# mLSTM and memory-attention block with a seven-product feed-forward layer

A Trainium2 kernel in Tile, and a series of changes to it. Each change is traced through the code, then its result is given.

The kernel runs an mLSTM with memory attention, an output projection and a 4096-wide feed-forward layer over 1024 tokens held as two halves of 512. Each fp32 operand of `mm3` is split into a high and a low float32r part, and `mm3` issues three matmuls per block into banks of the eight-slot `ps` tag. The feed-forward layer combines 2x2 blocks in seven products per pair; sixteen pairs run in `ROW` order, six of them begun early while `other_half` prepares operands. Weights arrive by `nc.sync` DMA in `raw`, `xr` and `hraw` tiles, sums go to `sum` tiles and splits to `w` tiles, and each pair's result sits in one of two `qk` slots before it is stored to `hd`. Recorded tile accesses give the semaphores, slots are taken per tag in the code's order of first writes, and `keep_in_program_order` and `issue_after` fix issue order where it is wanted.

## The inputs

The reference program's inputs, by name, type and shape:

~~~text
x: float32 [1, 1024, 1024]
mem: float32 [1, 256, 1024]
positions: int32 [1, 1024]
mem_norm: float32 [1024]
w_mem_kv: float32 [1024, 512]
norm_mix0: float32 [1024]
w_in0: float32 [1024, 2568]
b_igate0: float32 [4]
b_fgate0: float32 [4]
w_conv0: float32 [4, 768]
w_hnorm0: float32 [4, 192]
w_out0: float32 [1024, 1024]
norm_ffn0: float32 [1024]
w_ff1_0: float32 [1024, 4096]
w_ff2_0: float32 [4096, 1024]
norm_mix1: float32 [1024]
w_in1: float32 [1024, 928]
w_qnorm1: float32 [384]
w_uq1: float32 [384, 1152]
w_kvnorm1: float32 [256]
w_ukv1: float32 [256, 1536]
w_out1: float32 [1024, 1024]
norm_ffn1: float32 [1024]
w_ff1_1: float32 [1024, 4096]
w_ff2_1: float32 [4096, 1024]
final_norm: float32 [1024]
~~~

## The kernel

This version passes the check below. Parts that the changes do not touch are left out, as marked.

~~~python
from contextlib import ExitStack, nullcontext
import concourse.bass as bass
import concourse.tile as tile
from concourse import mybir
from concourse.masks import make_identity
from concourse._compat import with_exitstack
F32 = mybir.dt.float32
F32R = mybir.dt.float32r
AF = mybir.ActivationFunctionType
ALU = mybir.AluOpType
AX = mybir.AxisListType
P = 128
D = 1024
KB = D // P
S = 1024
HT = 512
TPH = HT // P
NMEM = 256
H = 4
DK = 96
DV = 192
VA = DV + 2
VCOL = 2 * DV + 4
DFF = 4096
NPAIR = DFF // (2 * P)
NCH = NPAIR // 2
EPS = 1e-6
SQK = 0.25 * DK ** -0.5
SMEM = 64 ** -0.5
@with_exitstack
def trunk_kernel(ctx, tc, a, out):
    nc = tc.nc
    V, A, G, T = nc.vector, nc.scalar, nc.gpsimd, nc.tensor
    const = ctx.enter_context(tc.tile_pool(name="const", bufs=1))
    wpool = ctx.enter_context(tc.tile_pool(name="w", bufs=1))
    qkx = ctx.enter_context(tc.tile_pool(name="qkx", bufs=2))
    cm = ctx.enter_context(tc.tile_pool(name="cm", bufs=2))
    psum = ctx.enter_context(tc.tile_pool(name="ps", bufs=8, space=bass.MemoryType.PSUM))
    dram = ctx.enter_context(tc.tile_pool(name="dr", bufs=2, space=bass.MemoryType.DRAM))
    def ps(name):
        return psum.tile([P, 512], F32, tag="ps", name=name)
    small = const.tile([P, 4 * KB + 32], F32, name="small")
    nc.scalar.dma_start(small[:, :4 * KB + 24], a["cols"])
    ones = const.tile([P, P], F32, name="ones")
    V.memset(ones, 1.0)
    spare = const.tile([P, 1], F32, name="spare")
# ... lines 47 to 50 left out
    ident = const.tile([P, P], F32, name="ident")
    make_identity(nc, ident)
    tri = const.tile([P, P], F32, name="tri")
    G.affine_select(tri, ones, pattern=[[1, P]], compare_op=ALU.is_ge, fill=0.0,
                    base=0, channel_multiplier=-1)
    last = cm.tile([P, P], F32, name="last", bufs=1)
    G.affine_select(last, ones, pattern=[[0, P]], compare_op=ALU.is_ge, fill=0.0,
                    base=-(P - 1), channel_multiplier=1)
    ones_r = cm.tile([P, P], F32R, name="ones_r", bufs=1)
    V.tensor_copy(ones_r, ones)
    mhalf = const.tile([P, 16], F32, name="mhalf")
# ... lines 62 to 64 left out
    gbias = const.tile([P, 2 * H], F32, name="gbias")
    xa = const.tile([P, 2, KB, HT], F32R, name="xa")
    queue = []
    def first_part_of(dst, src):
        if queue:
            with tc.issue_after(queue.pop()):
                i = A.activation(dst, src, AF.Copy)
            queue.append(i.ins)
        else:
            A.activation(dst, src, AF.Copy)
    def load_w(src, n, name, pool=None, engine=G):
        raw = wpool.tile([P, 512], F32, tag="raw", name=f"r_{name}", bufs=4)
        nc.sync.dma_start(raw[:, :n], src)
        if pool:
            w = pool.tile([P, 2, 2, 512], F32R, tag="hb", name=f"w_{name}", bufs=10)
            w = w[:, :, 0]
        else:
            w = wpool.tile([P, 2, 512], F32R, tag="w", name=f"w_{name}", bufs=5)
        first_part_of(w[:, 0, :n], raw[:, :n])
        i = engine.tensor_tensor(w[:, 1, :n], raw[:, :n], w[:, 0, :n], ALU.subtract)
        if engine is V:
            tc.keep_in_program_order(i)
        return w
    def mm3(out, lh, ll, rh, rl, start, stop, goes_on=False, keep=lambda i: None):
        keep(T.matmul(out, lhsT=lh, rhs=rh, start=start, stop=False, skip_group_check=goes_on))
        keep(T.matmul(out, lhsT=lh, rhs=rl, start=False, stop=False, skip_group_check=goes_on))
        keep(T.matmul(out, lhsT=ll, rhs=rh, start=False, stop=stop, skip_group_check=goes_on))
    def split(hi, lo, src):
        A.activation(hi, src, AF.Copy)
        V.tensor_tensor(lo, src, hi, ALU.subtract)
    def split_scaled(hi, lo, src, col):
        A.activation(hi, src, AF.Copy, scale=col)
        V.scalar_tensor_tensor(lo, src, col, hi, ALU.mult, ALU.subtract)
    def add_square(acc, src, first, nm):
        n = src.shape[-1]
        if first:
            A.activation(acc[:, :n], src, AF.Square)
        else:
            sq = cm.tile([P, HT], F32, tag="tmp", name=f"sq_{nm}")
            A.activation(sq[:, :n], src, AF.Square)
            V.tensor_tensor(acc[:, :n], acc[:, :n], sq[:, :n], ALU.add)
    def rms(acc, n, nm, parts=None):
# ... lines 107 to 114 left out
        t = cm.tile([P, HT], F32, tag="tmp", name=f"rt_{nm}")
        V.transpose(t[:, :n], p[:, :n])
        c = cm.tile([P, 2, 16], F32, tag="rms_c", name=f"rc_{nm}")
# ... lines 118 to 120 left out
        r = cm.tile([P, HT], F32, tag="rms_r", name=f"rr_{nm}")
        V.transpose(r[:, :n], c[:, 1, :nb].unsqueeze(2).broadcast_to([P, nb, 32]))
        return r, c[:, 1, :]
    def fast_rms(sums, n, nm):
        nb = n // 32
        p = ps(f"ssq_{nm}")
        for i, (o, s) in enumerate(sums):
            st["sum_end"] = T.matmul(p[:, :n], lhsT=o, rhs=s, start=i == 0, stop=i == len(sums) - 1).ins
        t = cm.tile([P, HT], F32, tag="tmp", name=f"rt_{nm}")
        V.transpose(t[:, :n], p[:, :n])
        c = cm.tile([P, 88], F32, tag="rms_o", name=f"rc_{nm}")[:, :48].rearrange("p (i b) -> p i b", i=3)
        z, y, u = (c[:, i, :nb] for i in range(3))
        V.tensor_scalar(z, t[:, :n].rearrange("p (b i) -> p b i", i=32)[:, :, 0], 1.0 / D, EPS, ALU.mult, ALU.add)
        A.activation(y, z, AF.Ln)
        st["exp"] = A.activation(y, y, AF.Exp, scale=-0.5).ins
        V.scalar_tensor_tensor(u, y, -0.5, y, ALU.mult, ALU.mult)
        V.tensor_tensor(u, u, z, ALU.mult)
        V.scalar_tensor_tensor(y, u, 1.5, y, ALU.add, ALU.mult)
        r = cm.tile([P, HT], F32, tag="rms_r", name=f"rr_{nm}")
        V.transpose(r[:, :n], y.unsqueeze(2).broadcast_to([P, nb, 32]))
        return r
    def rms_cols(c, n, nm):
        nt = n // P
        r = cm.tile([P, TPH], F32, tag="rms_k", name=f"rk_{nm}")
        cv = c[:, :4 * nt].rearrange("p (t q) -> p t q", q=4)
        for q in range(4):
            V.tensor_copy(r[32 * q:32 * q + 32, :nt], cv[32 * q:32 * q + 32, :, q])
        return r
    x1d = dram.tile([2, P, KB, HT], F32, tag="x1d", name="x1d", bufs=1)
    hd = dram.tile([NPAIR, P, 7, HT], F32, tag="hd", name="hd", bufs=1)
    later = []
    def wait(n):
        for _ in range(n):
            yield
    def run(dense, side=(), every=1, finish=True):
        side = iter(side)
        for i, _ in enumerate(dense):
            if i % every == every - 1:
                next(side, None)
            if later:
                later.pop(0)()
        if finish:
            for _ in side:
                pass
    def seq(*gens):
        for g in gens:
            yield from g
    att = ExitStack()
    mem = att.enter_context(tc.tile_pool(name="mem", bufs=1))
    at = att.enter_context(tc.tile_pool(name="at", bufs=1))
    kbd = mem.tile([P, 2, 2, 2 * NMEM], F32R, name="kbd")
    vmem = mem.tile([P, 2, 2, 2, 3, 64], F32R, name="vmem")
    halo = at.tile([P, 6, 3], F32, name="halo")
    whn = at.tile([P, H * DV], F32, name="whn")
    st = {}
    def load_x(h, k):
        raw = wpool.tile([P, HT], F32, tag="xr", name=f"x{h}{k}", bufs=2)
        nc.sync.dma_start(raw, a["xT"][h, :, k])
        if h == 0 and k < 2:
            col = g_mix[:, k:k + 1]
            V.tensor_scalar(xa[:, 0, k], raw, col, None, ALU.mult)
            V.scalar_tensor_tensor(xa[:, 1, k], raw, col, xa[:, 0, k], ALU.mult, ALU.subtract)
        else:
            split_scaled(xa[:, 0, k], xa[:, 1, k], raw, g_mix[:, k:k + 1])
        return raw
    def conv(h, b, qk):
        d = b + b // 3
        raw = qk[:, d]
        acc = at.tile([P, HT], F32, tag="cacc", name=f"ca{h}{b}", bufs=2)
# ... lines 190 to 198 left out
        th = cm.tile([P, HT], F32, tag="tmp", name=f"ct{h}{b}")
# ... lines 200 to 203 left out
    def project_qk(h):
        qk = qkx.tile([P, 8, HT], F32, tag="qk", name=f"qk{h}")
        st["qk", h] = qk
        acc = cm.tile([P, HT], F32, tag="acc", name=f"acc{h}")
# ... lines 208 to 232 left out
    def project_v(h):
        gi = at.tile([P, H, TPH], F32, tag="gi", name=f"gi{h}")
        gf = at.tile([P, H, TPH], F32, tag="gf", name=f"gf{h}")
        vs = []
        for t in range(TPH):
            v = at.tile([P, H, VA], F32, tag="v", name=f"v{h}{t}", bufs=4)
# ... lines 239 to 259 left out
    def project_o(h, nxt=None):
        gs = [at.tile([P, H, DV], F32, tag="g", name=f"g{h}{t}", bufs=4) for t in range(TPH)]
        st["g", h] = gs
        after = []
        hr = at.tile([P, TPH], F32, tag="hr", name=f"hr{h}", bufs=2)
# ... lines 265 to 287 left out
    def project_qmem(h):
        qm = mem.tile([P, 2, 2, HT], F32R, tag="qm", name=f"qm{h}")
        st["qm", h] = qm
        for b in range(2):
# ... lines 292 to 300 left out
            t = at.tile([P, HT], F32, tag="cacc", name=f"qmt{h}{b}", bufs=2)
# ... lines 302 to 304 left out
    def memory_load():
        xm = qkx.tile([P, KB, 2, NMEM], F32R, tag="qk", name="xm")
        acc = cm.tile([P, HT], F32, tag="acc", name="accm")
        for k in range(KB):
            raw = wpool.tile([P, HT], F32, tag="xr", name=f"xm{k}", bufs=2)
            nc.sync.dma_start(raw[:, :NMEM], a["memT"][:, k])
            split_scaled(xm[:, k, 0], xm[:, k, 1], raw[:, :NMEM], g_mem[:, k:k + 1])
            add_square(acc, raw[:, :NMEM], k == 0, f"m{k}")
            yield
        st["xm"] = xm, acc
    def memory_kv():
        xm, acc = st["xm"]
        zero = at.tile([P, HT], F32, tag="cacc", name="zero", bufs=2)
# ... lines 318 to 332 left out
        for b, p in enumerate(pk):
            t = at.tile([P, HT], F32, tag="cacc", name=f"mkt{b}", bufs=2)
# ... lines 335 to 357 left out
        for t in range(2):
            s = at.tile([P, HT], F32, tag="cacc", name=f"mvt{t}", bufs=2)
# ... lines 360 to 364 left out
    def gates(h):
        n = H * TPH
        fl = lambda t: t.rearrange("p h c -> p (h c)")
        nt = lambda nm, bufs=1: at.tile([P, n], F32, tag=nm, name=f"{nm}{h}", bufs=bufs)
        f, ii = fl(st["gf", h]), fl(st["gi", h])
        e, u, l, a_c = nt("ge"), nt("gu"), nt("gl"), nt("ga", 2)
        bp, end = (at.tile([P, 2 * n], F32, tag=nm, name=f"{nm}{h}") for nm in ("gbp", "gend"))
# ... lines 372 to 378 left out
        V.scalar_tensor_tensor(l, f, 0.0, l, ALU.min, ALU.subtract)
        yield from wait(3)
        p = ps(f"gb{h}")
        T.matmul(p[:, 0:n], lhsT=tri, rhs=l, start=True, stop=True)
        V.tensor_copy(b_s, p[:, 0:n])
        V.tensor_tensor(a_c, ii, b_s, ALU.subtract)
        yield from wait(2)
        pt = ps(f"ga{h}")
        T.transpose(pt[:n, :P], in_=a_c, identity=ident)
        aT = cm.tile([P, HT], F32, tag="tmp", name=f"gaT{h}")[:n, :2 * P].rearrange("p (i j) -> p i j", i=2)
        V.tensor_copy(aT[:, 0], pt[:n, :P])
        V.tensor_tensor_scan(aT[:, 1], aT[:, 0], aT[:, 0], -3.0e38, ALU.max, ALU.max)
        pd = dram.tile([n, P], F32, tag="pd", name=f"pd{h}")
# ... lines 392 to 399 left out
        mp = at.tile([P, H, TPH + 1], F32, tag="mprev", name=f"mp{h}", bufs=2)
# ... lines 401 to 421 left out
    def mlstm_chunk(h, t):
# ... lines 423 to 426 left out
        m = at.tile([P, H, P], F32, tag="m", name=f"m{nm}", bufs=2)
# ... lines 428 to 430 left out
        w = at.tile([P, H, P], F32, tag="wt", name=f"wt{nm}", bufs=2)
# ... lines 432 to 441 left out
        for i in range(H):
            T.matmul(p_s[:, i * P:(i + 1) * P], lhsT=qk[:DK, 4 + i, tok], rhs=qk[:DK, i, tok], start=True, stop=True)
        V.scalar_tensor_tensor(w.rearrange("p h j -> p (h j)"), p_s, SQK, w.rearrange("p h j -> p (h j)"),
                               ALU.mult, ALU.mult)
        if c < 2 * TPH - 1:
            pk = ps(f"k{nm}")
            for i in range(H):
                T.transpose(pk[:, i * DK:(i + 1) * DK], in_=qk[:DK, 4 + i, tok], identity=ident[:DK, :DK])
            uk = at.tile([P, H, DK], F32, tag="uk", name=f"uk{nm}", bufs=2)
            V.tensor_tensor(uk, pk[:, :H * DK].rearrange("p (h d) -> p h d", d=DK),
                            gt["u"][:, :, t].unsqueeze(2).broadcast_to([P, H, DK]), ALU.mult)
        yield
        C = st.get("C")
# ... lines 455 to 460 left out
        if c < 2 * TPH - 1:
            pc = [ps(f"c{nm}{j}") for j in range(2)]
            C2 = at.tile([DK, H, VA], F32, tag="C", name=f"C{nm}", bufs=2)
# ... lines 464 to 473 left out
        y, g = at.tile([P, H * DV], F32, tag="y", name=f"y{nm}", bufs=4), st["g", h][t]
        st["y", h, t] = y
        sc = at.tile([P, 5, H], F32, tag="sc", name=f"sc{nm}", bufs=2)
# ... lines 477 to 493 left out
    def scores(h, t):
        c, tok, qm = h * TPH + t, slice(t * P, (t + 1) * P), st["qm", h]
        cst = at.tile([P, 3, H], F32, tag="cst", name=f"cst{c}", bufs=2)
        nmax, sm, rs = (cst[:, i] for i in range(3))
        prs = []
        for b in range(2):
# ... lines 500 to 505 left out
            pr = at.tile([P, 2, NMEM], F32, tag="pr", name=f"pr{c}{b}", bufs=2)
# ... lines 507 to 515 left out
    def transposes(h, t, prs, pT):
        for b in range(2):
            pt = ps(f"ct{h * TPH + t}{b}")
            for e in range(2):
                for mb in range(2):
                    j = 2 * e + mb
                    T.transpose(pt[:, j * P:(j + 1) * P], in_=prs[b][:, e, mb * P:(mb + 1) * P], identity=ident)
            tok = slice(t % 2 * P, t % 2 * P + P)
            split(pT[:, 4 * b:4 * b + 4, 0, tok], pT[:, 4 * b:4 * b + 4, 1, tok],
                  pt.rearrange("p (j t) -> p j t", t=P))
    def values(h, t, pT):
        po = ps(f"co{h * TPH + t}")
        for b in range(2):
            o = po[:, b * 2 * P:(b + 1) * 2 * P]
            for e in range(2):
                for mb in range(2):
                    v = [vmem[:, mb, i, b].rearrange("p a d -> p (a d)")[:, 64 * e:64 * e + P] for i in range(2)]
                    j = 4 * b + 2 * e + mb
                    mm3(o, v[0], v[1], pT[:, j, 0], pT[:, j, 1], j % 4 == 0, j % 4 == 3)
        tok = slice((t - 1) * P, (t + 1) * P)
        V.tensor_copy(st["ym", h][:, :, tok], po.rearrange("p (b t) -> p b t", b=2))
    def tiles(h):
        st["ym", h] = at.tile([P, 2, HT], F32, tag="ym", name=f"ym{h}", bufs=2)
        pT = qkx.tile([P, 2 * H, 2, 2 * P], F32R, tag="qk", name=f"pT{h}")
        prs = scores(h, 0)
        yield from wait(3 - h)
        for t in range(TPH):
            transposes(h, t, prs, pT)
            if t < TPH - 1:
                prs = scores(h, t + 1)
            yield from wait(2)
            if t % 2:
                yield from wait(1)
                values(h, t, pT)
    def transpose_y(h, k):
        if k < 6:
            p = ps(f"yt{h}{k}")
            for t in range(TPH):
                T.transpose(p[:, t * P:(t + 1) * P], in_=st["y", h, t][:, k * P:(k + 1) * P], identity=ident)
        else:
            p = st["ym", h][:, k - 6]
        split(xa[:, 0, k], xa[:, 1, k], p)
    def project_out(h, nxt=None):
        acc = cm.tile([P, HT], F32, tag="acc", name=f"facc{h}")
        st["facc", h] = acc
        for b in range(KB):
            res = wpool.tile([P, HT], F32, tag="xr", name=f"res{h}{b}", bufs=2)
            nc.sync.dma_start(res, a["xT"][h, :, b])
            p = ps(f"wo{h}{b}")
            for u in range(2):
                w = load_w(a["w_out"][b, u], 512, f"wo{h}{b}{u}")
                for kk in range(4):
                    k = 4 * u + kk
                    c = slice(kk * P, (kk + 1) * P)
                    mm3(p, w[:, 0, c], w[:, 1, c], xa[:, 0, k], xa[:, 1, k], k == 0, k == KB - 1)
                if b == KB - 1 and nxt:
                    for k in range(4 * u, 4 * u + 4):
                        nxt(k)
                if u == 0:
                    yield
            if b == 0:
                x1 = st["x1", h] = qkx.tile([P, KB, HT], F32, tag="qk", name=f"x1{h}")
            V.tensor_tensor(x1[:, b], p, res, ALU.add)
            if h and b == KB - 1:
                sq = st["last_sq"] = cm.tile([P, HT], F32, tag="tmp", name="sq_last")
                st["squared"] = A.activation(sq, x1[:, b], AF.Square).ins
            else:
                add_square(acc, x1[:, b], b == 0, f"f{h}{b}")
            if b % 2:
                nc.sync.dma_start(x1d[h, :, b - 1:b + 1], x1[:, b - 1:b + 1])
            yield
    chunks = lambda h: seq(*(mlstm_chunk(h, t) for t in range(TPH)))
    run(project_qk(0))
    nc.sync.dma_start(gbias, a["gbias"].partition_broadcast(P))
    nc.sync.dma_start(whn, a["whn"].partition_broadcast(P))
    run(project_v(0), memory_load())
    run(seq(memory_kv(), project_qmem(0)), seq(wait(4), gates(0)))
# ... lines 593 to 598 left out
    fp = ctx.enter_context(tc.tile_pool(name="ff", bufs=1))
    def right_tile(nm):
        return fp.tile([P, 2, 2, HT], F32R, tag="hb", name=nm, bufs=10)
# ... lines 602 to 604 left out
    ORDER = ("1", "2", "6", "5", "7", "4", "3")
    BEGUN = 6
    ROW = [0, 1, 6, 2, 7, 3, 8, 4, 9, 5, *range(10, NPAIR)]
    def w_parts(pool, srcs, nm, homes=None, on=None, both=None, on_v="36"):
        raw = {}
        def load(key):
            tag, bufs = ("xr", 2) if key == "22" else ("raw", 4)
            r = wpool.tile([P, 512], F32, tag=tag, name=f"r_{nm}{key}", bufs=bufs)
            nc.sync.dma_start(r, srcs[key])
            raw[key] = r
        if both is not None:
            r = pool.tile([P, 2, 512], F32, tag="hraw", name=f"r_{nm}", bufs=2)
            nc.sync.dma_start(r, both.rearrange("i p c -> p i c"))
            raw["11"], raw["21"] = r[:, 0], r[:, 1]
        for key in srcs:
            if key in raw:
                continue
            if not homes:
                load(key)
            elif key in homes:
                raw[key] = homes[key]
                nc.sync.dma_start(raw[key], srcs[key])
        sums, made = {}, {}
        def comb(key, x, y, op, t=None):
            t = pool.tile([P, 512], F32, tag="sum", name=f"{key}_{nm}", bufs=3) if t is None else t
            i = (on or G).tensor_tensor(t, x, y, op)
            if on:
                tc.keep_in_program_order(i)
            sums[key] = t
            return t
        def add_up():
            comb("S1", raw["21"], raw["22"], ALU.add)
            comb("S2", sums["S1"], raw["11"], ALU.subtract)
        if homes:
            add_up()
            comb("S3", raw["11"], raw["21"], ALU.subtract)
        def get(i):
            if i not in made:
                made[i] = make(i, on or lows)
            return made[i]
        lows = None
        def again(*keys):
            nonlocal lows
            lows = V
            for key in keys:
                load(key)
        get.again = again
        def make(i, lows):
# ... lines 653 to 655 left out
                src = raw["12"]
            elif i == "6":
                if "S2" not in sums:
                    add_up()
                src = sums["S2"]
            elif i == "5":
                src = sums["S1"]
            elif i == "7":
                src = sums.get("S3") or comb("S3", raw["11"], raw["21"], ALU.subtract)
            elif i == "4":
                src = raw["22"]
            else:
                src = comb("S4", raw["12"], sums["S2"], ALU.subtract, sums["S2"])
            w = wpool.tile([P, 2, 512], F32R, tag="w", name=f"w{i}_{nm}", bufs=5)
            first_part_of(w[:, 0], src)
            engine = lows or (V if i in on_v else G)
            low = engine.tensor_tensor(w[:, 1], src, w[:, 0], ALU.subtract)
            if lows:
                tc.keep_in_program_order(low)
            return w
        return get
    def pair_parts(p, homes=None, on=None):
        return w_parts(fp, {f"{i + 1}{j + 1}": a["w_ff1"][2 * p + i, j] for i in range(2) for j in range(2)},
                       f"a{p}", homes, on, a["w_ff1"][2 * p:2 * p + 2, 0] if p not in ROW[:3] else None,
                       "3645" if p < BEGUN else "36")
    x0, dense = st["x1", 0], project_out(1)
    hraw = [fp.tile([P, 2, HT], F32, tag="hraw", name=f"hs_{i}", bufs=2) for i in range(2)]
    for i, _ in enumerate(dense):
        if i == 4:
            r = rms(st["facc", 0], HT, "f0", [T2[0][:, i, 0] for i in range(2)])[0]
            tc.keep_in_program_order(A.preload_act_table_set("natural_log_exp_and_others"))
        if i >= 6 and i < 14:
            b = i - 6
            V.scalar_tensor_tensor(x0[:, b], x0[:, b], gain(b), r, ALU.mult, ALU.mult)
            t = (B11 if b < 4 else B21)[b % 4 // 2][:, :, b % 2]
            split(t[:, 0], t[:, 1], x0[:, b])
        if i == 8:
            a0 = pair_parts(0, {"21": hraw[1][:, 0], "22": hraw[1][:, 1], "11": hraw[0][:, 1]})
            a0.again()
    x1_ = st["x1", 1]
    def other_half():
        r = fast_rms([(ones, st["facc", 1]), (ones, st["last_sq"])], HT, "f1")
        keep = tc.keep_in_program_order
        def high(dst, b, src):
            A.activation(dst[b // 2][:, 0, b % 2], src, AF.Copy)
        def low(dst, b, src):
            keep(V.tensor_tensor(dst[b // 2][:, 1, b % 2], src, dst[b // 2][:, 0, b % 2], ALU.subtract))
        def norm(k):
            keep(V.scalar_tensor_tensor(x1_[:, k], x1_[:, k], gain(k), r, ALU.mult, ALU.mult))
        def t1(b):
            keep(V.tensor_tensor(x0[:, b], x1_[:, b], x0[:, b], ALU.subtract))
            high(T1, b, x0[:, b])
        norm(0)
# ... lines 709 to 713 left out
        for b in range(4):
# ... lines 715 to 718 left out
            yield
            keep(V.tensor_tensor(x0[:, b], x1_[:, b + 4], x0[:, b], ALU.subtract))
            high(T2, b, x0[:, b])
            yield
# ... lines 723 to 729 left out
        for b in range(4):
            keep(V.tensor_tensor(x1_[:, b], x1_[:, b + 4], x1_[:, b], ALU.subtract))
            high(T3, b, x1_[:, b])
            yield
# ... lines 734 to 738 left out
        for b in range(4):
            keep(V.tensor_tensor(x0[:, b + 4], x0[:, b + 4], x0[:, b], ALU.subtract))
            high(T4, b, x0[:, b + 4])
            high(B22, b, x1_[:, b + 4])
# ... lines 743 to 752 left out
    SLOT = {i: n for n, i in enumerate(ORDER)}
    def keep_order(i):
        tc.keep_in_program_order(i)
        st["last_product"] = i.ins
    def product1(bank, w, i, start):
        r = right[i]
        for k in range(4):
            c = slice(k * P, (k + 1) * P)
            mm3(bank, w[:, 0, c], w[:, 1, c], r[k // 2][:, 0, k % 2], r[k // 2][:, 1, k % 2],
                start and k == 0, k == 3, not start, keep_order)
    def relu_square(dst, src):
        A.activation(dst, src, AF.Relu)
        A.activation(dst, dst, AF.Square)
    class Pair:
        pass
    def early():
        pairs = [Pair() for _ in range(BEGUN)]
        units, steps = {}, None
        def unit(u):
            if u < 2 * BEGUN:
                units[u] = load_w(a["w_ff1"][u // 2 * 2, u % 2], 512, f"e{u}", engine=G if u < 5 else V)
            elif u - 2 * BEGUN < 3:
                a0("657"[u - 2 * BEGUN])
        def sum_up(o):
            tc.keep_in_program_order(V.tensor_tensor(o.s0, o.s0, o.Y, ALU.add))
# ... lines 778 to 782 left out
        for j in range(2 * BEGUN):
            o = pairs[j // 2]
            if j % 2 == 0:
                o.p, o.X = j // 2, ps(f"fX{j // 2}")
                product1(o.X, units.pop(j), "1", True)
                if o.p:
                    tag = ("acc", "acc", "tmp", "tmp", "rms_r")[o.p - 1]
                    o.s0 = cm.tile([P, HT], F32, tag=tag, name=f"hs{o.p}")
                else:
                    o.s0 = hraw[0][:, 0]
                A.activation(o.s0, o.X, AF.Copy)
            else:
                o.Y = ps(f"fY{o.p}")
                if j == 1:
                    steps = other_half()
                    next(steps)
                    with tc.issue_after(st["sum_end"]):
                        product1(o.Y, units.pop(j), "2", True)
                else:
                    product1(o.Y, units.pop(j), "2", True)
            n = 4
            if j:
                unit(j + 4)
                n -= 1
            if j >= 2 and j % 2 == 0:
                sum_up(pairs[j // 2 - 1])
                n -= 1
# ... lines 810 to 813 left out
    def first_part(p):
        o = begun.get(p) or Pair()
        o.w = pair_parts(p, on=V if p == 1 else None) if p else a0
        if p not in begun:
            o.p, o.X, o.Y, o.Z = p, ps(f"fX{p}"), None, None
            product1(o.X, o.w("1"), "1", True)
        if p == 0:
            o.s = [None, hraw[0][:, 1], hraw[1][:, 0]]
        elif p == 1:
            o.s = [None, hraw[1][:, 1], cm.tile([P, HT], F32, tag="rms_r", name="hs_1")]
        elif p == ROW[2]:
            o.s = [hraw[0][:, 0], None, None]
        else:
            home(o)
        if p in begun:
            o.s[0] = o.s0
        else:
            A.activation(o.s[0], o.X, AF.Copy)
        return o
    def home(o):
        o.h = qkx.tile([P, 7, HT], F32, tag="qk", name=f"hq{o.p}")
        o.s = [o.h[:, SLOT[i]] for i in "173"]
    def second_part(o):
        o.Y = ps(f"fY{o.p}")
        product1(o.Y, o.w("2"), "2", True)
        V.tensor_tensor(o.s[0], o.s[0], o.Y, ALU.add)
        if o.p != ROW[2]:
            relu_square(o.s[0], o.s[0])
    def third_part(o):
        product1(o.X, o.w("6"), "6", False)
        if o.p == ROW[2]:
            s0 = o.s[0]
            home(o)
            relu_square(o.s[0], s0)
        A.activation(o.s[1], o.X, AF.Copy)
    def product5(o):
        o.Z = ps(f"fZ{o.p}")
        product1(o.Z, o.w("5"), "5", True)
    def product7(o):
        product1(o.X, o.w("7"), "7", False)
        A.activation(o.s[2], o.X, AF.Copy)
    def sixth_part(o):
        if o.p < 2:
            o.h = qkx.tile([P, 7, HT], F32, tag="qk", name=f"hq{o.p}")
        else:
            product7(o)
        h22 = o.h[:, SLOT["3"]]
        V.tensor_tensor(h22, o.s[2], o.Z, ALU.add)
        if o.p in begun:
            relu_square(o.h[:, SLOT["1"]], o.s[0])
        relu_square(h22, h22)
        for n in (0, 6):
            nc.sync.dma_start(hd[o.p, :, n], o.h[:, n])
    def fourth_part(o):
        product1(o.X, o.w("4"), "4", False)
        h21 = o.h[:, SLOT["2"]]
        relu_square(h21, o.X)
        nc.sync.dma_start(hd[o.p, :, 1], o.h[:, 1])
    def fifth_part(o):
        product1(o.Z, o.w("3"), "3", False)
        h12 = o.h[:, SLOT["7"]]
        st["h12"] = V.tensor_tensor(h12, o.s[1], o.Z, ALU.add).ins
        relu_square(h12, h12)
        if o.p < NPAIR - 2:
            h11, h21, t2, t1, _, t4, h22 = (o.h[:, n] for n in range(7))
            V.tensor_tensor(t1, h12, h11, ALU.subtract)
            V.tensor_tensor(h12, h22, h12, ALU.subtract)
            V.tensor_tensor(t2, h22, t1, ALU.subtract)
            V.tensor_tensor(t4, h21, t2, ALU.subtract)
            nc.sync.dma_start(hd[o.p, :, 2:6], o.h[:, 2:6])
        else:
            nc.sync.dma_start(hd[o.p, :, 4], o.h[:, 4])
    begun, steps, sum_up = early()
    begun, old = {o.p: o for o in begun}, None
    def go_on(n):
        for _ in range(n):
            next(steps, None)
    for p in ROW:
        cur = first_part(p)
        if p == 0:
            cur.w.again("12", "22")
            third_part(cur)
            sum_up(begun[BEGUN - 1])
            go_on(4)
            product5(cur)
            go_on(2)
            product7(cur)
        elif p == 1:
            third_part(cur)
            go_on(1)
            product5(cur)
            go_on(3)
            product7(cur)
            go_on(4)
            sixth_part(old)
            fourth_part(old)
            first = old
        elif p in begun:
            third_part(cur)
            fourth_part(old)
            fifth_part(old)
            product5(cur)
            sixth_part(cur)
        else:
            if p == ROW[2]:
                go_on(4)
                sixth_part(old)
                fifth_part(first)
            fourth_part(old)
            second_part(cur)
            fifth_part(old)
            third_part(cur)
            product5(cur)
            sixth_part(cur)
        old = cur
    x1 = []
    def load_x1(h):
        x1.append(qkx.tile([P, KB, HT], F32, tag="qk", name=f"xo{h}"))
        for b in range(0, KB, 4):
            nc.sync.dma_start(x1[h][:, b:b + 2], x1d[h, :, b:b + 2])
        for b in range(2, KB, 4):
            st["x1_loaded", h] = nc.sync.dma_start(x1[h][:, b:b + 2], x1d[h, :, b:b + 2]).ins
    def right_parts(c, n):
        raw = fp.tile([P, 2, HT], F32, tag="hraw", name=f"hr{c}{n}", bufs=2)
        with tc.issue_after(st["x1_loaded", n > 3]) if c == 0 and n else nullcontext():
            nc.sync.dma_start(raw, hd[2 * c:2 * c + 2, :, n].rearrange("q p t -> p q t"))
        t = right_tile(f"hb{c}{n}")
        split(t[:, 0], t[:, 1], raw)
        return t
    def product2(banks, w, r, start):
        for e in range(2):
            for k in range(2):
                c = slice((2 * e + k) * P, (2 * e + k + 1) * P)
                mm3(banks[e], w[:, 0, c], w[:, 1, c], r[:, 0, k], r[:, 1, k], start and k == 0, k == 1, not start)
    def add_out(i, h, o, banks):
        for e in range(2):
            x = x1[h][:, 4 * i + o.ob + e]
            V.tensor_tensor(x, x, banks[e], ALU.add)
    def two(nm, o):
        return [ps(f"{nm}{o.c}{o.ob}{e}") for e in range(2)]
    def quarter_first(c, q, rights):
        o = Pair()
        o.c, o.ob, o.r = c, 2 * q, rights
        o.w = w_parts(fp, {f"{i + 1}{j + 1}": a["w_ff2"][c, q, i, j] for i in range(2) for j in range(2)}, f"b{c}{q}")
        o.X = two("gX", o)
        if "1" not in rights:
            rights["1"] = right_parts(c, SLOT["1"])
        product2(o.X, o.w("1"), rights["1"], True)
        return o
    def step(o, i):
        if i not in o.r:
            o.r[i] = right_parts(o.c, SLOT[i])
        if i == "2":
# ... lines 967 to 982 left out
        else:
            product2(o.Z, o.w(i), o.r[i], False)
            add_out(0, 1, o, o.Z)
    last_pair, old = old, None
    queue.clear()
    for c in range(NCH - 1):
        rights = {}
        for q in range(2):
            if c == 0 and q == 0:
                rights["1"] = right_parts(c, SLOT["1"])
                load_x1(0)
            cur = quarter_first(c, q, rights)
            if c == 0 and q == 0:
                fourth_part(last_pair)
                fifth_part(last_pair)
                load_x1(1)
                rights["2"] = right_parts(c, SLOT["2"])
                with tc.issue_after(st["h12"]):
                    add_out(0, 0, cur, cur.X)
                with tc.issue_after(st["last_product"]):
                    step(cur, "2")
            else:
                add_out(0, 0, cur, cur.X)
            if old:
                step(old, "4")
            if c or q:
                step(cur, "2")
            if old:
                step(old, "3")
            for i in ("6", "5", "7"):
                step(cur, i)
            old = cur
    step(old, "4")
    step(old, "3")
    def last_chunk():
        c = NCH - 1
# ... lines 1019 to 1021 left out
        for h, t0, n in ((0, 0, HT), (1, 0, HT // 2), (1, HT // 2, HT // 2)):
            tok = slice(t0, t0 + n)
            acc = cm.tile([P, HT], F32, tag="acc", name=f"oacc{h}{t0}")
            for b in range(KB):
                i, q, e = b // 4, b // 2 % 2, b % 2
                if t0 == 0 and e == 0:
                    for j in range(2):
                        ws[b, j] = load_w(a["w_ff2"][c, q, i, j], 512, f"f2{b}{j}{h}",
                                          fp if h and b > 3 else None)
                p = ps(f"f2{b}{h}{t0}")
                for j in range(2):
                    w = ws[b - e, j]
                    for k in range(2):
                        cc = slice((2 * e + k) * P, (2 * e + k + 1) * P)
                        mm3(p[:, :n], w[:, 0, cc], w[:, 1, cc], hs[j, h][:, 0, k, tok], hs[j, h][:, 1, k, tok],
                            j == 0 and k == 0, j == 1 and k == 1)
                x = x1[h][:, b, tok]
                V.tensor_tensor(x, x, p[:, :n], ALU.add)
                if b < KB - 2 or t0 == 0:
                    add_square(acc, x, b == 0, f"o{h}{t0}{b}")
                else:
                    sq = fp.tile([P, HT], F32, tag="sum", name=f"sq_o{h}{t0}{b}", bufs=3)
                    A.activation(sq[:, :n], x, AF.Square)
                    late.append(sq)
                if waiting and b == 3:
                    outs.append(finish(*waiting))
            while outs:
                outs.pop()()
            if not late:
                late = fp.tile([P, 2, 2, HT], F32R, tag="hb", name=f"sum_o{h}{t0}", bufs=10)[:, 0]
# ... lines 1052 to 1056 left out
        finish(*waiting)()
    def finish(h, t0, n, sums):
        tok = slice(t0, t0 + n)
        r = fast_rms(sums, n, f"o{h}{t0}")
        on_pool = {(0, 0): range(KB), (1, 0): (0, 1, 3, 4, 5, 7), (1, HT // 2): (3, 7)}[h, t0]
        def write():
            for b in range(KB):
                o = x1[h][:, b, tok]
                A.activation(o, o, AF.Copy, scale=g_fin[:, b:b + 1])
                (G if b in on_pool else V).tensor_tensor(o, o, r[:, :n], ALU.mult)
                if b % 2:
                    nc.sync.dma_start(out[h, :, b - 1:b + 1, tok], x1[h][:, b - 1:b + 1, tok])
        return write
    last_chunk()
def _lay_out(i):
    import numpy as np
    c = np.ascontiguousarray
    def halves(xT, n):
        return c(xT.reshape(KB, P, -1, n).transpose(2, 1, 0, 3))
    def blocks(w):
        n = w.shape[1] // P
        return c(w.reshape(2, 4, P, n, P).transpose(3, 0, 2, 1, 4).reshape(n, 2, P, 512))
    def cols(v):
        return v.reshape(KB, P).T
# ... lines 1081 to 1095 left out
    return {
# ... lines 1097 to 1108 left out
        "w_out": blocks(i["w_out0"]),
        "w_ff1": blocks(i["w_ff1_0"]),
        "w_ff2": c(i["w_ff2_0"].reshape(NCH, 2, 2, P, 2, 2, 2, P).transpose(0, 5, 4, 2, 3, 6, 1, 7)
                   .reshape(NCH, 2, 2, 2, P, 512)),
    }
def kernel(**inputs):
    import numpy as np
    import concourse.bacc as bacc
    from concourse.bass_utils import run_bass_kernel_spmd
    need = ["x", "mem", "mem_norm", "w_mem_kv", "norm_mix0", "w_in0", "b_igate0", "b_fgate0", "w_conv0",
            "w_hnorm0", "w_out0", "norm_ffn0", "w_ff1_0", "w_ff2_0", "final_norm"]
    arrays = _lay_out({k: np.asarray(inputs[k]) for k in need})
    nc = bacc.Bacc("TRN2", target_bir_lowering=False, num_devices=1)
    aps = {k: nc.dram_tensor(k, v.shape, mybir.dt.from_np(v.dtype), kind="ExternalInput").ap()
           for k, v in arrays.items()}
    out = nc.dram_tensor("out", (2, P, KB, HT), F32, kind="ExternalOutput").ap()
    with tile.TileContext(nc, schedule_with_timeline_sim=True) as tc:
        trunk_kernel(tc, aps, out)
    r = run_bass_kernel_spmd(nc, [arrays], core_ids=[0])
# ... lines 1128 to 1130 left out
~~~

## The check

Each version is built for the chip and then run in the instruction-level simulator with its race detector on. The run must end, and the outputs must be finite and agree with the reference within bounds. A version can fail by a data race (a PSUM bank conflict among them), a semaphore race, a deadlock, NaN or inf, wrong values, a read of memory that it has not written, or a refusal by the build. The simulator fills memory that was never written with NaN and refuses most reads of bytes that still belong to an earlier tile. Tile gives a tile its slot at its first write; tiles of one tag take their slots in the order in which the code first writes them, while other ready work may be reordered; a deadlock over slots is found when the kernel is built.

## Change 1, to the kernel above

~~~diff
--- before.py
+++ after.py
@@ -625,8 +625,8 @@
                 raw[key] = homes[key]
                 nc.sync.dma_start(raw[key], srcs[key])
         sums, made = {}, {}
-        def comb(key, x, y, op, t=None):
-            t = pool.tile([P, 512], F32, tag="sum", name=f"{key}_{nm}", bufs=3) if t is None else t
+        def comb(key, x, y, op):
+            t = pool.tile([P, 512], F32, tag="sum", name=f"{key}_{nm}", bufs=3)
             i = (on or G).tensor_tensor(t, x, y, op)
             if on:
                 tc.keep_in_program_order(i)
@@ -665,10 +665,10 @@
             elif i == "4":
                 src = raw["22"]
             else:
-                src = comb("S4", raw["12"], sums["S2"], ALU.subtract, sums["S2"])
+                src = comb("S4", raw["12"], sums["S2"], ALU.subtract)
             w = wpool.tile([P, 2, 512], F32R, tag="w", name=f"w{i}_{nm}", bufs=5)
-            first_part_of(w[:, 0], src)
-            engine = lows or (V if i in on_v else G)
+            A.activation(w[:, 0], src, AF.Copy)
+            engine = lows or (V if i in "36" else G)
             low = engine.tensor_tensor(w[:, 1], src, w[:, 0], ALU.subtract)
             if lows:
                 tc.keep_in_program_order(low)
@@ -676,8 +676,7 @@
         return get
     def pair_parts(p, homes=None, on=None):
         return w_parts(fp, {f"{i + 1}{j + 1}": a["w_ff1"][2 * p + i, j] for i in range(2) for j in range(2)},
-                       f"a{p}", homes, on, a["w_ff1"][2 * p:2 * p + 2, 0] if p not in ROW[:3] else None,
-                       "3645" if p < BEGUN else "36")
+                       f"a{p}", homes, on)
     x0, dense = st["x1", 0], project_out(1)
     hraw = [fp.tile([P, 2, HT], F32, tag="hraw", name=f"hs_{i}", bufs=2) for i in range(2)]
     for i, _ in enumerate(dense):
@@ -830,8 +829,10 @@
         else:
             A.activation(o.s[0], o.X, AF.Copy)
         return o
+    def result(o):
+        o.h = qkx.tile([P, 7, HT], F32, tag="qk", name=f"hq{o.p}")
     def home(o):
-        o.h = qkx.tile([P, 7, HT], F32, tag="qk", name=f"hq{o.p}")
+        result(o)
         o.s = [o.h[:, SLOT[i]] for i in "173"]
     def second_part(o):
         o.Y = ps(f"fY{o.p}")
@@ -853,9 +854,7 @@
         product1(o.X, o.w("7"), "7", False)
         A.activation(o.s[2], o.X, AF.Copy)
     def sixth_part(o):
-        if o.p < 2:
-            o.h = qkx.tile([P, 7, HT], F32, tag="qk", name=f"hq{o.p}")
-        else:
+        if o.p >= 2:
             product7(o)
         h22 = o.h[:, SLOT["3"]]
         V.tensor_tensor(h22, o.s[2], o.Z, ALU.add)
@@ -888,8 +887,15 @@
     def go_on(n):
         for _ in range(n):
             next(steps, None)
+    nxt = None
     for p in ROW:
-        cur = first_part(p)
+        if p == ROW[2]:
+            old.w("4")
+            go_on(4)
+            first.w("3")
+            old.w("3")
+            fifth_part(first)
+        cur, nxt = nxt or first_part(p), None
         if p == 0:
             cur.w.again("12", "22")
             third_part(cur)
@@ -897,16 +903,20 @@
             go_on(4)
             product5(cur)
             go_on(2)
+            nxt = first_part(1)
+            nxt.w("6")
             product7(cur)
         elif p == 1:
             third_part(cur)
             go_on(1)
             product5(cur)
+            old.w("4")
             go_on(3)
             product7(cur)
             go_on(4)
+            result(old)
+            fourth_part(old)
             sixth_part(old)
-            fourth_part(old)
             first = old
         elif p in begun:
             third_part(cur)
@@ -916,9 +926,8 @@
             sixth_part(cur)
         else:
             if p == ROW[2]:
-                go_on(4)
+                result(old)
                 sixth_part(old)
-                fifth_part(first)
             fourth_part(old)
             second_part(cur)
             fifth_part(old)
~~~

The change writes S4 to its own `sum` tile, replaces `first_part_of` and the `both` load in the pair weights, and makes pair 1's first part and several weight splits earlier. Two things are to be checked: whether `S4` finds one of three `sum` slots free when `fifth_part(old)` follows `third_part(cur)`, and whether the hoisted splits' `w`, `raw` and `xr` tiles get slots in the new order.

`ROW` puts pair 6, which is not begun, directly before begun pair 2, and `bufs=3` bounds the `sum` tag. Iteration 6 first writes S1, S2 and S3 of pair 6. S1 ends with split "5" and S3 with split "7"; S2 stays until `src = comb("S4", raw["12"], sums["S2"], ALU.subtract)` reads it. In iteration 2, `third_part(cur)` makes split "6", and `add_up()` gives both free slots to S1 and S2 of pair 2. `fifth_part(old)` then needs a slot for pair 6's S4 with 3 of 3 held.

S2 of pair 6 leaves only through that S4. S2 of pair 2 feeds pair 2's S4, a later `sum` tile. S1 of pair 2 leaves through split "5", whose `w` tile is first written after pair 6's "3" tile, which copies S4. No slot returns.

The hoisted tiles fit: 4 of 4 `raw` and 2 of 2 `xr` slots are held after `nxt = first_part(1)`, and all are read before pair 6 loads. At most 3 of 5 `w` tiles wait.

Verdict: it deadlocks.

Result: the version deadlocked.

~~~text
DeadlockException: Deadlock detected!
Tile r_a711_5075 (needed by I-5076, InstDMACopy from kernel.py::613) is waiting for a slot of tag 'raw' of pool 'w' (bufs=4); all of that tag's slots are held by r_a211_4962, r_a212_4964, r_a221_4966, r_a612_4817.
Tile S4_a6_5009 (needed by I-5010, InstTensorTensor from kernel.py::630) is waiting for a slot of tag 'sum' of pool 'ff' (bufs=3); all of that tag's slots are held by S1_a2_4971, S2_a2_4973, S2_a6_4902.
Tile r_a322_5228 (needed by I-5229, InstDMACopy from kernel.py::613) is waiting for a slot of tag 'xr' of pool 'w' (bufs=2); all of that tag's slots are held by r_a222_4968, r_a722_5081.
[cut]
~~~

## Change 2, to the kernel above

~~~diff
--- before.py
+++ after.py
@@ -907,18 +907,16 @@
             go_on(4)
             sixth_part(old)
             fourth_part(old)
-            first = old
+            go_on(4)
+            sixth_part(cur)
+            fifth_part(old)
         elif p in begun:
             third_part(cur)
             fourth_part(old)
+            product5(cur)
             fifth_part(old)
-            product5(cur)
             sixth_part(cur)
         else:
-            if p == ROW[2]:
-                go_on(4)
-                sixth_part(old)
-                fifth_part(first)
             fourth_part(old)
             second_part(cur)
             fifth_part(old)
@@ -932,11 +930,10 @@
         for b in range(0, KB, 4):
             nc.sync.dma_start(x1[h][:, b:b + 2], x1d[h, :, b:b + 2])
         for b in range(2, KB, 4):
-            st["x1_loaded", h] = nc.sync.dma_start(x1[h][:, b:b + 2], x1d[h, :, b:b + 2]).ins
+            nc.sync.dma_start(x1[h][:, b:b + 2], x1d[h, :, b:b + 2])
     def right_parts(c, n):
         raw = fp.tile([P, 2, HT], F32, tag="hraw", name=f"hr{c}{n}", bufs=2)
-        with tc.issue_after(st["x1_loaded", n > 3]) if c == 0 and n else nullcontext():
-            nc.sync.dma_start(raw, hd[2 * c:2 * c + 2, :, n].rearrange("q p t -> p q t"))
+        nc.sync.dma_start(raw, hd[2 * c:2 * c + 2, :, n].rearrange("q p t -> p q t"))
         t = right_tile(f"hb{c}{n}")
         split(t[:, 0], t[:, 1], raw)
         return t
~~~

The change finishes pair 0 and runs pair 1's `sixth_part` inside the `p == 1` branch, runs `product5(cur)` before `fifth_part(old)` for begun pairs, and drops the `x1_loaded` ordering from `right_parts`. Two things are to be checked: whether `hq1` can take a `qk` slot when `sixth_part(cur)` first writes it, and whether each `hr` load still follows the writes to its `hd` rows without `issue_after`.

Before `sixth_part(cur)`, `go_on` advances `other_half` by 4, 2, 1, 3, 4 and 4 steps, 18 in all, the count that the kernel makes before pair 1's `sixth_part`. Only `first_part(6)` moves behind it, and for `ROW[2]` that call makes no `qk` tile. The tag order stays the two `x1` tiles, `hq0`, `hq1`, `hq6`. With two slots, `hq0` and `hq1` follow the two `x1` tiles, and no `go_on` comes later to hold one. In the begun branch, `product5(cur)` at pair 2 brings the banks to at most X2 to X5, X6, Z6 and Z2, 7 of 8.

`hd` is a `dram.tile`, so its accesses are recorded. For pairs 0 and 1, `sixth_part` stores columns 0 and 6, `fourth_part` column 1, and `fifth_part` columns 2 to 5, all ahead of `right_parts(0, n)` in the code. Each load therefore waits for those stores' completion. The dropped edge pointed at loads of `x1d`; by the Trainium skill's DMA page, queue order does not order completion, so it guarded no `hd` byte.

Verdict: it passes the check.

Result: the version passed the check.

## Change 3, to the kernel above

~~~diff
--- before.py
+++ after.py
@@ -1,4 +1,4 @@
-from contextlib import ExitStack, nullcontext
+from contextlib import ExitStack
 import concourse.bass as bass
 import concourse.tile as tile
 from concourse import mybir
@@ -932,11 +932,10 @@
         for b in range(0, KB, 4):
             nc.sync.dma_start(x1[h][:, b:b + 2], x1d[h, :, b:b + 2])
         for b in range(2, KB, 4):
-            st["x1_loaded", h] = nc.sync.dma_start(x1[h][:, b:b + 2], x1d[h, :, b:b + 2]).ins
+            nc.sync.dma_start(x1[h][:, b:b + 2], x1d[h, :, b:b + 2])
     def right_parts(c, n):
         raw = fp.tile([P, 2, HT], F32, tag="hraw", name=f"hr{c}{n}", bufs=2)
-        with tc.issue_after(st["x1_loaded", n > 3]) if c == 0 and n else nullcontext():
-            nc.sync.dma_start(raw, hd[2 * c:2 * c + 2, :, n].rearrange("q p t -> p q t"))
+        nc.sync.dma_start(raw, hd[2 * c:2 * c + 2, :, n].rearrange("q p t -> p q t"))
         t = right_tile(f"hb{c}{n}")
         split(t[:, 0], t[:, 1], raw)
         return t
~~~

The change removes the `issue_after` edge that placed chunk 0's `hr` loads behind the `x1` loads, together with the `x1_loaded` entries and the `nullcontext` import. Two things are to be checked: whether each `hr` load still waits for the writes to the `hd` rows it reads, and whether the `x1` and `hr` loads obtain their `qk` and `hraw` slots in whatever order they are issued.

`hd` comes from `dram.tile`, so stores to it and loads from it are recorded as accesses of one tile. Chunk 0 reads pairs 0 and 1, whose `sixth_part`, `fourth_part` and `fifth_part` store columns 0 and 6, column 1, and columns 2 to 5 during the pair loop. The removed edge covered six loads, `c == 0` with `n` from 1 to 6, and pointed at loads of `x1d`. The Trainium skill's DMA page orders dependent DMAs by completion semaphore, not by queue position. Each `hr` load keeps that wait on its stores.

In `qk`, `xo0` follows `hq14`, finished by `fifth_part(old)` in iteration 15, and `xo1` follows `hq15`, finished by `fifth_part(last_pair)` before `load_x1(1)`. In `hraw`, `hr00` and `hr01` follow `r_a14` and `r_a15`, last read for S3 in `product7`. An `hr` tile is read only by its `split`, into ten `hb` slots of which chunk 0 takes seven. No `hr` load of chunk 0 needs an `x1` tile, so dropping the edge closes no circle.

Verdict: it passes the check.

Result: the version passed the check.

## Change 4, on top of change 2

~~~diff
--- before.py
+++ after.py
@@ -1,4 +1,4 @@
-from contextlib import ExitStack, nullcontext
+from contextlib import ExitStack
 import concourse.bass as bass
 import concourse.tile as tile
 from concourse import mybir
@@ -888,7 +888,7 @@
     def go_on(n):
         for _ in range(n):
             next(steps, None)
-    for p in ROW:
+    for p in range(NPAIR):
         cur = first_part(p)
         if p == 0:
             cur.w.again("12", "22")
~~~

The change runs the main pair loop in numeric order instead of `ROW` order, while `ROW` still selects the special cases, and removes the unused `nullcontext` import. Two things are to be checked: whether `r_a2` can take an `hraw` slot given the remaining accesses to `hs_0` and `hs_1`, and whether `hq2` can take a `qk` slot when `third_part` first writes it.

`r_a2` is the `both` load of pair 2, made in `first_part(2)` because 2 is not in `ROW[:3]`; `hs_0` and `hs_1` hold the two `hraw` slots. Pair 6 now runs four iterations after pair 2, and its `o.s = [hraw[0][:, 0], None, None]` still writes and reads `hs_0` there. `hs_1` carries pair 1's `o.s[1]` in `hraw[1][:, 1]`. Its last read is in `fifth_part(old)`, which iteration 2 places after `first_part(2)` and `third_part(cur)`.

That read adds product "3" of pair 1. `keep_order` keeps its matmuls behind product "6" of pair 2. Product "6" needs S2 of pair 2, made from `raw["21"]` and `raw["11"]`, both inside `r_a2`. So `r_a2` waits for `hs_1`, `hs_1` for product "3", product "3" for product "6", and product "6" for `r_a2`, with 2 of 2 slots held.

For `hq2`, `hq0` ends with `fifth_part(old)` in the `p == 1` branch, so one of the two `qk` slots comes free. The build stops at `r_a2`.

Verdict: it deadlocks.

Result: the version deadlocked.

~~~text
DeadlockException: Deadlock detected!
Tile r_a2_4814 (needed by I-4815, InstDMACopy from kernel.py::617) is waiting for a slot of tag 'hraw' of pool 'ff' (bufs=2); all of that tag's slots are held by hs_0_3951, hs_1_3952.
Tile r_a512_5146 (needed by I-5147, InstDMACopy from kernel.py::613) is waiting for a slot of tag 'raw' of pool 'w' (bufs=4); all of that tag's slots are held by r_a112_4675, r_a212_4816, r_a312_4926, r_a412_5036.
Tile r_a322_4928 (needed by I-4929, InstDMACopy from kernel.py::613) is waiting for a slot of tag 'xr' of pool 'w' (bufs=2); all of that tag's slots are held by r_a122_4679, r_a222_4818.
If the tiles on a line above must be live at the same time, raise bufs= for their tag or give some of them another tag.
  line 1122, in kernel: with tile.TileContext(nc, schedule_with_timeline_sim=True) as tc:
~~~

## Change 5, on top of change 3

~~~diff
--- before.py
+++ after.py
@@ -665,7 +665,7 @@
             elif i == "4":
                 src = raw["22"]
             else:
-                src = comb("S4", raw["12"], sums["S2"], ALU.subtract, sums["S2"])
+                src = comb("S4", raw["12"], sums["S2"], ALU.subtract)
             w = wpool.tile([P, 2, 512], F32R, tag="w", name=f"w{i}_{nm}", bufs=5)
             first_part_of(w[:, 0], src)
             engine = lows or (V if i in on_v else G)
~~~

The change makes `comb` write S4 into a new `sum` tile instead of over S2. Two things are to be checked: whether one of the three `sum` slots is free for `S4` when `fifth_part(old)` runs between `third_part(cur)` and `product5(cur)`, and whether one is free for it when `step(old, "3")` runs among the `w_ff2` quarters.

`fifth_part` asks for `o.w("3")`, and the changed line makes S4 a new tile of tag `sum`, `bufs=3`. Where begun pair 2 follows pair 6 in `ROW`, the first writes of that tag run S1, S2, S3 of pair 6, then S1, S2 of pair 2 from `third_part(cur)`, then S4 of pair 6 from `fifth_part(old)`. Splits "5" and "7" of pair 6 release its S1 and S3, and pair 2's sums take those slots. The third slot holds S2 of pair 6, which S4 has yet to read.

S4 of pair 6 thus meets 3 of 3 slots held. S2 of pair 6 waits for this S4. S2 of pair 2 waits for pair 2's S4, later in the tag. S1 of pair 2 waits for split "5" in `product5(cur)`, whose `w` tile comes after that of split "3", and split "3" copies S4.

Among the `w_ff2` quarters, `step(old, "3")` precedes `cur`'s `"6", "5", "7"`, so of the earlier sums only the old S2 still has to hold a slot there. The build stops earlier, at pair 6.

Verdict: it deadlocks.

Result: the version deadlocked.

~~~text
DeadlockException: Deadlock detected!
Tile r_a812_5331 (needed by I-5332, InstDMACopy from kernel.py::613) is waiting for a slot of tag 'raw' of pool 'w' (bufs=4); all of that tag's slots are held by r_a212_4964, r_a312_5220, r_a612_4780, r_a712_5075.
Tile r_a3_5218 (needed by I-5219, InstDMACopy from kernel.py::617) is waiting for a slot of tag 'hraw' of pool 'ff' (bufs=2); all of that tag's slots are held by r_a2_4962, r_a7_5073.
Tile S4_a6_5007 (needed by I-5008, InstTensorTensor from kernel.py::630) is waiting for a slot of tag 'sum' of pool 'ff' (bufs=3); all of that tag's slots are held by S1_a2_4969, S2_a2_4971, S2_a6_4902.
Tile r_a322_5222 (needed by I-5223, InstDMACopy from kernel.py::613) is waiting for a slot of tag 'xr' of pool 'w' (bufs=2); all of that tag's slots are held by r_a222_4966, r_a722_5077.
[cut]
~~~
